# A change to a kernel

A Trainium2 kernel in raw Bass. Each change is traced through the code before it is run; then its result is given, and at the end why.

## The inputs

From the reference program:

~~~python
D_MODEL = 1024
BATCH = 1
SEQ = 256
DEPTH = 1
DEC_BATCH = 1
DEC_SEQ = 1024
PAST_LEN = 128
D_MIX = D_MODEL
POOL_WIDTH = D_MIX // 2
POOL_WINDOWS = (2, 4, 8, 16)
POOL_GROUP = POOL_WIDTH // len(POOL_WINDOWS)
MLSTM_WIDTH = D_MIX - POOL_WIDTH
MLSTM_HEADS = 4
MLSTM_HEAD_DIM = MLSTM_WIDTH // MLSTM_HEADS
CHUNK = 128
N_GATE_COLS = 4 * MLSTM_HEADS
OFF_POOL = 0
OFF_Q = OFF_POOL + POOL_WIDTH
OFF_K = OFF_Q + MLSTM_WIDTH
OFF_V = OFF_K + MLSTM_WIDTH
OFF_O = OFF_V + MLSTM_WIDTH
OFF_G = OFF_O + MLSTM_WIDTH
P_IN = OFF_G + N_GATE_COLS
N_GROUPS = 4
EXPERTS_PER_GROUP = 8
N_EXPERTS = N_GROUPS * EXPERTS_PER_GROUP
TOP_K_INNER = 2
D_EXPERT = D_MODEL // 2
MOE_BLOCK = 128
EPS = 1e-6
kernel_name = "hymba_pool_mlstm_hmoe_encoder"
_drawn_inputs = setup_inputs
def setup_inputs(seed: int = 0) -> dict:
    key = jax.random.key(seed)
    ks = jax.random.split(key, 20)
    f32 = jnp.float32
    nrm = lambda k, shape, s: jax.random.normal(k, shape, f32) * s
    H = MLSTM_HEADS
    i_bias = nrm(ks[6], (DEPTH, 2 * H), 0.1)
    f_bias = jnp.tile(jnp.linspace(3.0, 6.0, H, dtype=f32), 2)[None, :] + nrm(ks[7], (DEPTH, 2 * H), 0.1)
    return {
        "x_prompt": nrm(ks[0], (BATCH, SEQ, D_MODEL), 1.0),
        "x_sample": nrm(ks[1], (DEC_BATCH, DEC_SEQ, D_MODEL), 1.0),
        "norm1_g": 1.0 + nrm(ks[2], (DEPTH, D_MODEL), 0.05),
        "w_in": nrm(ks[3], (DEPTH, D_MODEL, P_IN), D_MODEL ** -0.5),
        "pool_w": nrm(ks[4], (DEPTH, len(POOL_WINDOWS), POOL_GROUP, POOL_GROUP), POOL_GROUP ** -0.5),
        "pool_scale": 1.0 + nrm(ks[5], (DEPTH, POOL_WIDTH), 0.1),
        "gate_b": jnp.concatenate([i_bias, f_bias], axis=-1),
        "head_norm_g": 1.0 + nrm(ks[8], (DEPTH, MLSTM_WIDTH), 0.05),
        "w_out": nrm(ks[9], (DEPTH, D_MIX, D_MODEL), D_MIX ** -0.5),
        "norm2_g": 1.0 + nrm(ks[10], (DEPTH, D_MODEL), 0.05),
        "router_group_w": nrm(ks[11], (DEPTH, D_MODEL, N_GROUPS), D_MODEL ** -0.5),
        "router_group_b": nrm(ks[12], (DEPTH, N_GROUPS), 0.01),
        "router_expert_w": nrm(ks[13], (DEPTH, D_MODEL, N_GROUPS, EXPERTS_PER_GROUP), D_MODEL ** -0.5),
        "router_expert_b": nrm(ks[14], (DEPTH, N_GROUPS, EXPERTS_PER_GROUP), 0.01),
        "expert_w_gate": nrm(ks[15], (DEPTH, N_EXPERTS, D_MODEL, D_EXPERT), D_MODEL ** -0.5),
        "expert_w_up": nrm(ks[16], (DEPTH, N_EXPERTS, D_MODEL, D_EXPERT), D_MODEL ** -0.5),
        "expert_w_down": nrm(ks[17], (DEPTH, N_EXPERTS, D_EXPERT, D_MODEL), D_EXPERT ** -0.5),
        "final_norm_g": 1.0 + nrm(ks[18], (D_MODEL,), 0.05),
    }
def setup_inputs(seed=0):
    import zlib
    import numpy as np
    out = dict(_drawn_inputs(seed))
    spreads = {}
    factors = {'router_group_b': 3.399, 'router_expert_b': 3.554}
    for name, (base, spread) in spreads.items():
        noise = np.random.default_rng([zlib.crc32(name.encode()), seed]).standard_normal(out[name].shape)
        drawn = base * np.exp(spread * noise) if base else spread * noise
        out[name] = __import__('jax').numpy.asarray(drawn.astype(out[name].dtype))
    for name, factor in factors.items():
        out[name] = (out[name] * factor).astype(out[name].dtype)
    return out
~~~

## The kernel

This version passes the check below. Parts that the changes do not touch are left out, as marked.

~~~python
from contextlib import ExitStack
import numpy as np
import concourse.bass as bass
from concourse import mybir
F32 = mybir.dt.float32
F32R = mybir.dt.float32r
BF16 = mybir.dt.bfloat16
I32 = mybir.dt.int32
ALU = mybir.AluOpType
ACT = mybir.ActivationFunctionType
AX = mybir.AxisListType
P = 128
KB = 1024
EPS = 1e-6
MASKED = -1e30
def build(nc, x_prompt, x_sample, norm1_g, w_in, pool_w, pool_scale, gate_b, head_norm_g, w_out,
          norm2_g, router_group_w, router_group_b, router_expert_w, router_expert_b,
          expert_w_gate, expert_w_up, expert_w_down, final_norm_g, y_prompt, y_sample):
    S0, D = x_prompt.shape[1:]
    S1 = x_sample.shape[1]
    T = S0 + S1
    NT = T // P
    C0 = S0 // P
    KD = D // P
    NG = pool_w.shape[1]
    WINDOWS = (2, 4, 8, 16)
    H = head_norm_g.shape[1] // P
    PW, MW = NG * P, H * P
    GR = router_group_w.shape[2]
    EPG = router_expert_w.shape[3]
    E = GR * EPG
    F = expert_w_gate.shape[3]
    KF = F // P
    NL = GR + E
    CAP = T
# ... lines 36 to 42 stand in the diff
    rows_dram = nc.dram_tensor("gate_rows", (NT, H // 2, 4, 2, P), F32).ap()
    units_dram = nc.dram_tensor("mlstm_units", (NT, H // 2, P, 5, 2, P), F32).ap()
# ... lines 45 to 48 left out
    def at(name, off, shape, dt):
        return nc.alloc_sbuf_tensor_at(name, shape, dt, offset=off)
    def const(name, shape, dt=F32):
        size = int(np.prod(shape[1:])) * (2 if dt == BF16 else 4)
        off = top[0]
        top[0] += (size + 31) // 32 * 32
        return at(name, off, shape, dt)
    ident = const("ident", [P, P])
# ... lines 57 to 70 left out
    rowval = const("rowval", [P, 2, NT], I32)
# ... lines 72 to 77 left out
    slot_i = const("slot_i", [P, NT, 2], I32)
    ROWS = top[0]
    inter_rows = const("inter_rows", [P, T])
    negm_rows = const("negm_rows", [P, T])
    mixf = at("mixf", ROWS, [P, 2, KD, P], F32)
    rt = at("rt", ROWS + 8 * KB, [P, 512], F32)
    sentinel = at("sentinel", ROWS, [80, E * CAP // 80], I32)
    mprev = const("mprev", [64, NT])
    mlast = const("mlast", [64, NT])
    rgs = const("rgs", [P, NT, GR])
# ... lines 88 to 94 stand in the diff
    xT_lo = at("xT_lo", X0 + 40 * KB, [P, KD, T], F32R)
    W0 = X0 + 80 * KB
    w_hi = at("w_hi", W0, [P, 4, KD, P], F32R)
    w_lo = at("w_lo", W0 + 16 * KB, [P, 4, KD, P], F32R)
    w_st = at("w_st", W0 + 32 * KB, [P, 2, KD, P], F32)
    Q0 = W0 + 40 * KB
# ... lines 101 to 111 left out
    g1_b = at("g1_b", A0 + 20 * KB, [P, D], F32)
# ... lines 113 to 117 left out
    END = V0 + 8 * KB
# ... lines 119 to 133 left out
    N_FAR = 4
# ... lines 135 to 143 left out
    def cbuf(name, shape, dt=F32):
# ... lines 145 to 151 left out
    x1 = at("x1", END - 4 * NT * D, [P, NT, D], F32)
    g2_b = at("g2_b", X0 + 72 * KB, [P, D], F32)
# ... lines 154 to 157 left out
    def mbuf(name, shape, dt=F32):
# ... lines 159 to 161 left out
    NST, NRG = 12, 6
    gx = mbuf("gx", [P, 2, D])
    yo = mbuf("yo", [P, 2, D])
    sg = mbuf("sg", [P, F])
    hh = mbuf("hh", [P, F])
    e_st = mbuf("e_st", [P, NST, 2, 512])
# ... lines 168 to 172 left out
    ht_lo = mbuf("ht_lo", [P, 2, KF, P], F32R)
    rows_to = mbuf("rows_to", [P, NT * E + 1], I32)
# ... lines 175 to 183 stand in the diff
    ctx = ExitStack()
    with ctx:
# ... lines 186 to 192 stand in the diff
        small_done, first_load = sem("small_done"), sem("first_load")
        pool_step, consts_done, bias_zero, edges_done, gate_slot_zero = (
            sem(n) for n in ("pool_step", "consts_done", "bias_zero", "edges_done", "gate_slot_zero"))
        sq_done, root_done, xn_done, xt_ready, xhi_done, xlo_done = (
            sem(n) for n in ("sq_done", "root_done", "xn_done", "xt_ready", "xhi_done", "xlo_done"))
        pads_zero, whi_done, wlo_done, proj_ready, act_took, gates_took, v_took = (
            sem(n) for n in ("pads_zero", "whi_done", "wlo_done", "proj_ready", "act_took", "gates_took", "v_took"))
        pooled, mixer_ready, ev_full = sem("pooled"), sem("mixer_ready"), sem("ev_full")
        g_abs, g_exp, g_ln, rows_ready, turned, dec_ready, cols_done, v_ones, inter_done, rows_out = (
            sem(n) for n in ("g_abs", "g_exp", "g_ln", "rows_ready", "turned", "dec_ready", "cols_done", "v_ones",
                             "inter_done", "rows_out"))
        blk_in = [sem(f"blk_in{i}") for i in range(5)]
        blk_out = [sem(f"blk_out{i}") for i in range(5)]
        masked, kq_ready, wgt_done, s_done = (sem(n) for n in ("masked", "kq_ready", "wgt_done", "s_done"))
        tile_in = [sem(f"tile_in{i}") for i in range(NT)]
        num_ready, kv_ready, rdn_done, state_done, h_done = (
            sem(n) for n in ("num_ready", "kv_ready", "rdn_done", "state_done", "h_done"))
# ... lines 210 to 216 stand in the diff
                             "mixhi_done", "mixlo_done"))
        out_ready, x1_done, x1root_done, xn2_done, x1T_ready, x1T_done, logits_ready, logits_taken = (
            sem(n) for n in ("out_ready", "x1_done", "x1root_done", "xn2_done", "x1T_ready", "x1T_done", "logits_ready",
                             "logits_taken"))
        xn2_out = [sem(f"xn2_out{i}") for i in range(2)]
        list_out = [sem(f"list_out{i}") for i in range(2)]
        chosen_done, rank_ready, slots_done, count_ready, rounds_done, wexp_done = (
            sem(n) for n in ("chosen_done", "rank_ready", "slots_done", "count_ready", "rounds_done", "wexp_done"))
        e_load = [sem(f"e_load{i}") for i in range(NST)]
        first_rows, later_rows = sem("first_rows"), sem("later_rows")
        gx_load = [sem(f"gx_load{i}") for i in range(2)]
        ehi_done, elo_done, piece_used, no_row, gx_zero, ext_ready, exhi_done, exlo_done = (
            sem(n) for n in ("ehi_done", "elo_done", "piece_used", "no_row", "gx_zero",
                             "ext_ready", "exhi_done", "exlo_done"))
        sg_done, h_ready, ht_ready, hthi_done, htlo_done, y_left, y_right, row_picked, row_placed = (
# ... lines 232 to 238 stand in the diff
        U, G, U_LAST, O, K, Q, VV = 0, NG - 1, NG, NG + 1, NG + 1 + H, NG + 1 + 2 * H, NG + 1 + 3 * H
# ... lines 240 to 291 left out
            return step not in (C0 - 1, NT - 1)
        def states_kept(n):
            return sum(carries(m // 2) for m in range(n))
        def unit_sem(n):
            return n if n < N_FAR else N_FAR + (n - N_FAR) % 4
        def unit_signals(n):
            return 32 if n < N_FAR else 16
        def units_signalled(i, upto=NU):
            return sum(unit_signals(n) for n in range(upto) if unit_sem(n) == i)
        def complete_after(t):
            return 2 * (C0 if t < C0 else max(t, NT - 1 + C0 - t) + 1)
        order = sorted(range(NT), key=complete_after)
# ... lines 304 to 325 left out
        def slot_loads(i, b):
            return 8 * i + 16 - 8 * b
# ... lines 328 to 332 left out
        def gu_piece(i, c):
            if isinstance(i, int) and i == 0:
                return c, c, c % NRG, 1
            return 12 * i - 4 + c, (8 + c) % NST, (2 + c) % NRG, i + c // 4
# ... lines 337 to 341 left out
        def _(sp):
            def slice_in(m):
# ... lines 344 to 353 left out
                c = COL[first] + (m - first) * P
# ... lines 355 to 361 stand in the diff
                (wpool[:, :, :], pool_w[0].rearrange("g c e -> c g e")),
# ... lines 363 to 366 left out
                (g2_cols[:, :], norm2_g[0].rearrange("(p k) -> p k", k=KD)),
                (rbias[:, 0:GR], router_group_b[0:1, :].broadcast_to([P, GR])),
                (rbias[:, GR:NL], router_expert_b[0:1].rearrange("a g e -> a (g e)").broadcast_to([P, E])),
            ):
                sp.dma_start(dst, src).then_inc(consts_in, 16)
# ... lines 372 to 387 left out
            def block_in(i):
# ... lines 389 to 399 left out
                rows = rows_dram[ck, pair, :, :, :]
                for tile, first, stop in stages[st]:
                    n = min(stop, 4) - first
                    sp.dma_start(tile[:, 0:n, :, :].rearrange("p j h n -> p (j h n)"),
                                 rows[first:first + n, :, :].rearrange("j h n -> (j h n)").unsqueeze(0)
                                 .broadcast_to([P, n * 2 * P])).then_inc(blk_in[st], 16)
# ... lines 406 to 412 left out
            def unit_load(n):
                step, d, ck = unit(n)
                if n >= N_FAR + 4:
                    sp.wait_ge(num_ready, n - 3)
                    wait(sp, kv_ready, states_kept(n - 3))
                arrived = tile_in[unit_sem(n)]
                first, stop = (WGT_B, KEY_B + 1) if d else (WGT_F, QI_F + 1)
                parts = 2 * (stop - first)
                src = units_dram[ck, :, :, first:stop, :, :].rearrange("b p j h n -> p b (j h) n")
                if n < N_FAR:
                    for pair in range(H // 2):
                        t = 2 * n + pair
                        sp.dma_start(first_units[:, 0:parts, t * P:(t + 1) * P], src[:, pair, :, :]).then_inc(arrived, 16)
                    return
                sp.dma_start(units[(n - N_FAR) % 4][:, :, 0:parts, :], src).then_inc(arrived, 16)
# ... lines 428 to 480 left out
                        mixer_in(i)
# ... lines 482 to 488 stand in the diff
                x_again(i)
            def piece_in(piece, src, d2):
                number, slot, _, _ = piece
                wait(sp, elo_done, number - NST + 1)
                dst = e_st[:, slot, :, :]
# ... lines 494 to 524 left out
            n_half = load_half_steps(sp)
            with sp.Fori(2, n_half) as j:
                step(2 * j)
                step(2 * j + 1)
# ... lines 529 to 542 stand in the diff
        def _(pool):
            def x_in_tile(t):
# ... lines 545 to 550 left out
            pool.memset(ident[:, :], 0.0).then_inc(pool_step, 1)
# ... lines 552 to 571 left out
            pool.iota(rowval[:, :, :], pattern=[[T, 2], [P, NT]], base=0, channel_multiplier=1).then_inc(consts_done, 1)
            pool.iota(sentinel[:, :], pattern=[[0, E * CAP // 80 // P], [1, P]], base=2 * T,
                      channel_multiplier=0).then_inc(pool_step, 1)
            pool.iota(ramp_i[:, 0:EPG], pattern=[[-1, EPG]], base=EPG, channel_multiplier=0).then_inc(pool_step, 1)
            pool.iota(ramp_i[:, EPG:EPG + E], pattern=[[1, E]], base=0, channel_multiplier=0).then_inc(pool_step, 1)
# ... lines 577 to 589 stand in the diff
                    logw = stage_part(stage_of(i), WGT_B if d else WGT_F)
                    ins = pool.affine_select(out=logw, in_=logw, compare_op=ALU.is_ge, fill=MASKED, base=0,
                                             pattern=[[0, 2], [sign, P]], channel_multiplier=-sign)
                ins.then_inc(masked, 1)
            def entries_out(i):
                pool.wait_ge(slots_done, i + 1)
                for k in range(2):
                    pool.indirect_dma_start(
                        out=list_dram, out_offset=bass.IndirectOffsetOnAxis(ap=slot_i[:, i, k:k + 1], axis=0),
                        in_=rowval[:, k, order[i]:order[i] + 1], in_offset=None).then_inc(list_out[i % 2], 16)
# ... lines 600 to 611 left out
            def rows_in(i, b):
                wait(pool, ext_ready, i - 1)
# ... lines 614 to 619 stand in the diff
                    rows = row_of[:, b:b + 1]
                pool.indirect_dma_start(
                    out=gx[:, b, :], out_offset=None, in_=xn2_dram,
                    in_offset=bass.IndirectOffsetOnAxis(ap=rows, axis=0),
                    bounds_check=2 * T - 1, oob_is_err=False).then_inc(gx_load[b], 16)
            def rows_out(i, b):
                pool.wait_ge(y_left, i + 1)
                pool.wait_ge(y_right, i + 1)
                pool.tensor_copy(row_to[:, b:b + 1], rows_to[:, bass.ds(i, 1)]).then_inc(row_placed, 1)
                pool.wait_ge(row_placed, i + 1)
                pool.sem_inc(pool_past, 1)
# ... lines 631 to 655 stand in the diff
                (a_hi, a_lo), (b_hi, b_lo) = a, b
                pe.matmul(out, a_hi, b_hi, start=start, stop=False)
                pe.matmul(out, a_hi, b_lo, start=False, stop=False)
                return pe.matmul(out, a_lo, b_hi, start=False, stop=stop)
            def one_row(row):
                return ident[0:64, row:row + 1].broadcast_to([64, P])
            def x_transposes(t):
# ... lines 663 to 665 left out
                for k in range(KD):
                    last = pe.transpose(psum[:, 4 + 2 * (t % 2) + k // 4, (k % 4) * P:(k % 4 + 1) * P],
# ... lines 668 to 673 left out
            def mix_pooled(g):
# ... lines 675 to 677 left out
                for s in range(len(SEGS)):
# ... lines 679 to 684 left out
                    for col, seq, m in parts:
                        first = pos[seq] + a + col - (S0 if seq else 0)
                        last = pe.matmul(out[:, col:col + m], wpool[:, g, :], u_ext[:, g, first:first + m],
# ... lines 688 to 706 left out
            for n, (kind, m, s) in enumerate(proj):
# ... lines 708 to 711 left out
                for k in range(KD):
                    last = product3(psum[:, n % 4, 0:length], (w_hi[:, m % 4, k, :], w_lo[:, m % 4, k, :]),
# ... lines 714 to 721 left out
                if kind == "o" and n + 1 < NPROJ and proj[n + 1][0] == "k":
                    pe.wait_ge(ev_full, place["a", NG - 1, 2] + 1)
                    pe.wait_ge(rows_ready, 1)
                    for c in range(NT):
                        for kind, row in enumerate((g_m, g_i, g_b)):
                            o = (c % 3) * 108 + kind * 36
                            last = pe.transpose(psum[:, 4 + c // 3, o:o + 36], row[0:36, c * P:(c + 1) * P],
                                                ident[0:36, 0:36])
                    last.then_inc(turned, 1)
                    for r in range(2 * H):
                        last = pe.matmul(psum[:, 7, 256 + r * NT:256 + (r + 1) * NT], one_row(32 * (r // H) + r % H), mlast[:, :],
                                         start=True, stop=True)
                    last.then_inc(dec_ready, 1)
            for t in range(NT):
# ... lines 736 to 741 left out
                for k in range(KD):
                    tok = slice(t * P, (t + 1) * P)
                    last = product3(psum[:, n % 4, :], (xT_hi[:, k, tok], xT_lo[:, k, tok]),
                                    (w_hi[:, :, k, :], w_lo[:, :, k, :]), k == 0, k == KD - 1)
                last.then_inc(proj_ready, 1)
            def unit_rows(n):
                step, d, ck = unit(n)
                pe.wait_ge(tile_in[unit_sem(n)], units_signalled(unit_sem(n), n + 1))
                if n >= 2:
                    pe.wait_ge(h_done, n - 1)
                    wait(pe, state_done, states_kept(n - 1))
                for h in range(H):
# ... lines 754 to 756 left out
                    last = pe.matmul(out, unit_part(n, h), v[:, ck, h, :], start=from_zero(step), stop=True)
                last.then_inc(num_ready, 1)
                for h in range(H):
                    keys = unit_part(n, 2 * H + h) if d else kT[:, h, ck * P:(ck + 1) * P]
                    if carries(step):
                        last = pe.matmul(psum[:, 4 * (n % 2) + 2 + h // 2, (h % 2) * (P + 1):(h % 2 + 1) * (P + 1)],
# ... lines 763 to 765 left out
            def h_transposes(i):
# ... lines 767 to 769 left out
                for k in range(H):
                    last = pe.transpose(psum[:, 4 if i else 2, k * P:(k + 1) * P],
# ... lines 772 to 844 left out
            def ex_transposes(i, b):
                pe.wait_ge(gx_load[b], slot_loads(i, b))
                wait(pe, exlo_done, i)
                for k in range(KD):
                    last = pe.transpose(psum[:, 2 + k // 4, (k % 4) * P:(k % 4 + 1) * P], gx[:, b, k:D:KD], ident[:, :])
                last.then_inc(ext_ready, 1)
            def gate_up(i, b):
                pe.wait_ge(exlo_done, i + 1)
                wait(pe, h_ready, i)
                for c in range(8):
                    number, _, r, _ = gu_piece(i, c)
                    pe.wait_ge(elo_done, number + 1)
                    for kk in range(2):
                        k = 2 * (c // 2) + kk
                        last = product3(psum[:, c % 2, :], (ex_hi[:, b, k, :], ex_lo[:, b, k, :]),
                                        (e_hi[:, r, kk, :], e_lo[:, r, kk, :]), k == 0, k == KD - 1)
                    last.then_inc(piece_used, 1)
            def down(piece, i, b, turned=None):
# ... lines 863 to 865 left out
                for c in range(4):
                    number, _, r, _ = piece(c)
                    pe.wait_ge(elo_done, number + 1)
                    for half in range(2):
                        last = product3(psum[:, 4 + half, :], (ht_hi[:, b, c, :], ht_lo[:, b, c, :]),
                                        (e_hi[:, r, half, :], e_lo[:, r, half, :]), c == 0, c == 3)
                    last.then_inc(piece_used, 1)
                    if turned is not None and c == 1:
                        h_turn(turned)
            def h_turn(i):
                pe.wait_ge(h_ready, i + 1)
                for k in range(KF):
                    last = pe.transpose(psum[:, 6, k * P:(k + 1) * P], hh[:, k:F:KF], ident[:, :])
                last.then_inc(ht_ready, 1)
            def step(i, b):
                gate_up(i, b)
# ... lines 882 to 887 stand in the diff
            step(1, 1)
            step(2, 0)
            step(3, 1)
            n_half = load_half_steps(pe)
            with pe.Fori(2, n_half) as j:
# ... lines 893 to 897 left out
        def _(act):
            steps = [0]
            def link(ins):
                steps[0] += 1
                ins.then_inc(act_step, 1)
                act.wait_ge(act_step, steps[0])
# ... lines 904 to 1146 left out
            n_half = load_half_steps(act)
# ... lines 1148 to 1150 left out
            last_i = 2 * n_half - 1
            for c in range(4):
                hi_part(last_piece(last_i, c))
                if c == 0:
# ... lines 1155 to 1164 stand in the diff
        def _(dve):
            steps = [0]
            def link(ins):
                steps[0] += 1
                ins.then_inc(dve_step, 1)
                dve.wait_ge(dve_step, steps[0])
            def w_part(m):
                dve.wait_ge(whi_done, m + 1)
                dve.tensor_tensor(w_lo[:, m % 4, :, :], w_st[:, m % 2, :, :], w_hi[:, m % 4, :, :].bitcast(F32),
                                  ALU.subtract).then_inc(wlo_done, 1)
            def x_part(t):
                dve.wait_ge(xhi_done, t + 1)
                b = 4 + 2 * (t % 2)
                for half in range(2):
                    k = slice(4 * half, 4 * half + 4)
                    ins = dve.tensor_tensor(xT_lo[:, k, t * P:(t + 1) * P],
                                            psum[:, b + half, :].rearrange("p (k n) -> p k n", k=4),
                                            xT_hi[:, k, t * P:(t + 1) * P].bitcast(F32), ALU.subtract)
                ins.then_inc(xlo_done, 1)
            dve.memset(epsc[:, :], EPS)
            dve.memset(onec[:, :], 1.0).then_inc(small_done, 1)
# ... lines 1186 to 1192 stand in the diff
                if t >= 2:
                    dve.wait_ge(xt_ready, t - 1)
                dve.scalar_tensor_tensor(out=xn[:, t % 2, :], in0=x_in[:, t % 3, :], scalar=stat[:, 1, t:t + 1],
                                         in1=g1_b[:, :], op0=ALU.mult, op1=ALU.mult).then_inc(xn_done, 1)
# ... lines 1197 to 1260 left out
            def gate_rows_stabilised():
# ... lines 1262 to 1267 left out
                for a, b in ((0, S0), (S0, T)):
                    ins = dve.tensor_tensor_scan(g_m[:, a:b], g_b[:, a:b], g_e[:, a:b], 0.0, ALU.add, ALU.max)
                link(ins)
                m_end = ends(g_m)
# ... lines 1272 to 1278 stand in the diff
                                              op0=ALU.mult, op1=ALU.subtract))
                link(dve.tensor_tensor(chunked(g_f), chunked(g_e), per_chunk(mlast), ALU.subtract))
# ... lines 1281 to 1284 left out
                dve.tensor_tensor(mlast[:, :], mprev[:, :], mlast[:, :], ALU.subtract).then_inc(rows_ready, 1)
# ... lines 1286 to 1396 left out
            def residual(i):
# ... lines 1398 to 1400 left out
                x1_t = x1[:, t, :].rearrange("p (a n) -> p a n", a=2)
                dve.tensor_tensor(x1_t, x1_t, two(2 * b), ALU.add).then_inc(x1_done, 1)
            def second_norm(i):
                b, t = i % 2, order[i]
                dve.wait_ge(x1root_done, i + 1)
                link(dve.reciprocal(stat[:, 3, i:i + 1], stat[:, 3, i:i + 1]))
# ... lines 1407 to 1413 stand in the diff
            gtop, gr, etop, er, etop2 = (rt[:, 52 + i:53 + i] for i in range(5))
            eq, oh_g, oh_e = rt[:, 60:68], rt[:, 68:72], rt[:, 72:88]
            esel, esel2 = rt[:, 88:96], rt[:, 96:104]
            emask, both, prod, rank = rt[:, 128:160], rt[:, 160:224], rt[:, 224:288], rt[:, 288:320]
            slot_f = rt[:, 320:322]
# ... lines 1419 to 1465 left out
            for t in range(NT + 1):
# ... lines 1467 to 1478 left out
                if t + 4 < NT:
# ... lines 1480 to 1496 stand in the diff
                    k = slice(4 * half, 4 * half + 4)
                    ins = dve.tensor_tensor(ex_lo[:, b, k, :], psum[:, 2 + half, :].rearrange("p (k n) -> p k n", k=4),
                                            ex_hi[:, b, k, :].bitcast(F32), ALU.subtract)
                ins.then_inc(exlo_done, 1)
            def ht_lo_part(i, b):
                dve.wait_ge(hthi_done, i + 1)
                dve.tensor_tensor(ht_lo[:, b, :, :], psum[:, 6, :].rearrange("p (k n) -> p k n", k=KF),
                                  ht_hi[:, b, :, :].bitcast(F32), ALU.subtract).then_inc(htlo_done, 1)
            def y_half(i, b, whole):
# ... lines 1506 to 1515 stand in the diff
                if not split:
                    lo_part(gu_piece(i, 2))
                if not isinstance(i, int) or i >= 2:
                    y_half(i - 2, b, down_piece(i - 1, 3)[0] + 1)
                for c in range(max(split, 3), 8):
# ... lines 1521 to 1527 stand in the diff
                lo_part(gu_piece(0, c))
            dve.memset(rows_to[:, NT * E:NT * E + 1], 2 * T).then_inc(no_row, 1)
            for c in range(2, 6):
                if c == 5:
# ... lines 1532 to 1545 stand in the diff
            with dve.Fori(2, n_half) as j:
                step(2 * j, 0)
                step(2 * j + 1, 1)
            last_i = 2 * n_half - 1
            for c in range(4):
                lo_part(last_piece(last_i, c))
# ... lines 1552 to 1575 stand in the diff
def kernel(**inputs):
    import numpy as _np
# ... lines 1578 to 1591 left out
~~~

## The check

Each version is built for the chip and then run in the instruction-level simulator with its race detector on. The run must end, and the outputs must be finite and agree with the reference within bounds. A version can fail by a data race, a semaphore race, a deadlock, NaN or inf, wrong values, a read of memory that it has not written, or a refusal by the build. The simulator fills memory that was never written with NaN and refuses most reads of bytes that still belong to an earlier tile.

## Change 1, to the kernel above

~~~diff
--- before.py
+++ after.py
@@ -36,7 +36,9 @@
     SEGS = [(0, 512), (512, 512), (1024, 256)]
     assert (NT, KD, NG, H, KF, E) == (10, 8, 4, 4, 4, 32) and D == 1024
     xn2_dram = nc.dram_tensor("xn2_scratch", (2 * T, D), F32).ap()
-    y_dram = nc.dram_tensor("expert_rows", (2 * T + P, D), F32).ap()
+    w_dram = nc.dram_tensor("entry_weights", (2 * T, 1), F32).ap()
+    last_dram = nc.dram_tensor("last_expert_rows", (P, D), F32).ap()
+    y_dram = nc.dram_tensor("expert_rows", (2 * T, D), F32).ap()
     list_dram = nc.dram_tensor("row_lists", (CAP * E, 1), I32).ap()
     pooled_dram = nc.dram_tensor("pooledT", (PW, T), F32).ap()
     ogate_dram = nc.dram_tensor("ogateT", (MW, T), F32).ap()
@@ -88,7 +90,7 @@
     rd21 = const("rd21", [P, NT])
     wts = const("wts", [P, 4, NT])
     chosen = const("chosen", [P, NT, E], BF16)
-    half_steps = const("half_steps", [1, 4], I32)
+    half_steps = const("half_steps", [P, 4], I32)
     R0 = (top[0] + 63) // 64 * 64
     X0 = R0
     xT_hi = at("xT_hi", X0, [P, KD, T], F32R)
@@ -175,9 +177,14 @@
     row_of = mbuf("row_of", [P, 2], I32)
     row_to = mbuf("row_to", [P, 2], I32)
     assert m_off[0] <= END - 4 * NT * D
-    gf_b = at("gf_b", X0, [P, D], F32)
-    f_y = at("f_y", X0 + 4 * KB, [P, NT, 2, D], F32)
-    f_sq = at("f_sq", X0 + (4 + 8 * NT) * KB, [P, D], F32)
+    w_rows = at("w_rows", ROWS, [2 * NT, P], F32)
+    w_row = at("w_row", ROWS + KB, [P, 2], F32)
+    slot_e = at("slot_e", ROWS + KB + 64, [P, NT, 2], I32)
+    in_last = at("in_last", ROWS + KB + 192, [P, NT, 2], F32)
+    last_key = at("last_key", ROWS + KB + 320, [P, NT, 2], F32)
+    last_min = at("last_min", ROWS + KB + 448, [P, NT], F32)
+    rest_rows = at("rest_rows", ROWS + KB + 512, [P, NT, 2], I32)
+    last_rows = at("last_rows", ROWS + KB + 640, [P, NT], I32)
     psum = nc.alloc_psum_tensor("psum", [P, 8, 512], F32)
     def two(i):
         return psum[:, i:i + 2, :]
@@ -186,7 +193,7 @@
         ctx.enter_context(nc.allow_non_contiguous_dma(reason="one word to a partition"))
         def sem(name):
             return ctx.enter_context(nc.semaphore(name))
-        consts_in, g1_in, list_set, rw_done = sem("consts_in"), sem("g1_in"), sem("list_set"), sem("rw_done")
+        consts_in, norms_in, table_set, rw_done = sem("consts_in"), sem("norms_in"), sem("table_set"), sem("rw_done")
         x_load = [sem(f"x_load{i}") for i in range(3)]
         w_load = [sem(f"w_load{i}") for i in range(2)]
         ev_out = [sem(f"ev_out{i}") for i in range(4)]
@@ -210,7 +217,6 @@
         wo_load = [sem(f"wo_load{i}") for i in range(2)]
         wohi_done, wolo_done = sem("wohi_done"), sem("wolo_done")
         c_in = [sem(f"c_in{i}") for i in range(2)]
-        g2_in = sem("g2_in")
         xc_in = [sem(f"xc_in{i}") for i in range(2)]
         hsum_done, hss_done, hroot_done, hrecip_done, hn_done, hT_ready, mixf_done, mixhi_done, mixlo_done = (
             sem(n) for n in ("hsum_done", "hss_done", "hroot_done", "hrecip_done", "hn_done", "hT_ready", "mixf_done",
@@ -232,7 +238,9 @@
             sem(n) for n in ("sg_done", "h_ready", "ht_ready", "hthi_done", "htlo_done", "y_left", "y_right",
                              "row_picked", "row_placed"))
         y_out = [sem(f"y_out{i}") for i in range(2)]
-        f_out, gf_in, f_sum, f_root, f_done = sem("f_out"), sem("gf_in"), sem("f_sum"), sem("f_root"), sem("f_done")
+        f_out, f_root, f_done = sem("f_out"), sem("f_root"), sem("f_done")
+        weights_step = sem("weights_step")
+        factor_in = [sem(f"factor_in{i}") for i in range(2)]
         pool_past = sem("pool_past")
         dve_step, act_step = sem("dve_step"), sem("act_step")
         block = ctx.enter_context(nc.Block())
@@ -355,7 +363,7 @@
                 sp.dma_start(w_st[:, m % 2, :, :],
                              w_in[0, :, c:c + P].rearrange("(p k) n -> p k n", k=KD)).then_inc(w_load[m % 2], 16)
             sp.dma_start(x_in[:, 0, :], tokens(0, x_prompt, x_sample)).then_inc(first_load, 16)
-            sp.dma_start(g1_b[:, :], norm1_g[0:1, :].broadcast_to([P, D])).then_inc(g1_in, 16)
+            sp.dma_start(g1_b[:, :], norm1_g[0:1, :].broadcast_to([P, D])).then_inc(norms_in, 16)
             slice_in(0)
             slice_in(1)
             for dst, src in (
@@ -482,7 +490,7 @@
             sp.wait_ge(h_done, NU)
             sp.wait_ge(state_done, states_kept(NU))
             x_again(0)
-            sp.dma_start(g2_b[:, :], norm2_g[0:1, :].broadcast_to([P, D])).then_inc(g2_in, 16)
+            sp.dma_start(g2_b[:, :], norm2_g[0:1, :].broadcast_to([P, D])).then_inc(norms_in, 16)
             x_again(1)
             for i in range(2, NT):
                 mixer_in(i)
@@ -529,14 +537,14 @@
             last = 2 * n_half - 1
             for c in range(4):
                 down_in(last_piece(last, c), last, c)
-            for b in range(2):
-                sp.wait_ge(y_out[b], 16 * n_half)
-            sp.dma_start(gf_b[:, :], final_norm_g.rearrange("(a d) -> a d", a=1).broadcast_to([P, D])).then_inc(gf_in, 16)
-            for t in range(NT):
-                for k in range(2):
-                    sp.dma_start(f_y[:, t, k, :], y_dram[k * T + t * P:k * T + (t + 1) * P, :]).then_inc(tile_in[t], 16)
-            for t in range(NT):
-                sp.wait_ge(f_done, t + 1)
+            sp.wait_ge(elo_done, gu_piece(last, 4)[0] + 1)
+            sp.dma_start(e_st[:, gu_piece(0, 0)[1], :, :].rearrange("p a n -> p (a n)"),
+                         final_norm_g.rearrange("(a d) -> a d", a=1).broadcast_to([P, D])).then_inc(norms_in, 16)
+            sp.wait_ge(y_left, last + 1)
+            sp.wait_ge(y_right, last + 1)
+            sp.dma_start(last_dram[:, :], yo[:, 1, :]).then_inc(y_out[1], 16)
+            for i, t in enumerate(order):
+                sp.wait_ge(f_done, i + 1)
                 sp.dma_start(tokens(t, y_prompt, y_sample), x1[:, t, :]).then_inc(f_out, 16)
             sp.wait_ge(f_out, 16 * NT)
         @block.gpsimd
@@ -577,13 +585,13 @@
             pool.wait_ge(pool_step, 6)
             pool.tensor_copy(ramp[:, :], ramp_i[:, 0:EPG]).then_inc(consts_done, 1)
             pool.tensor_copy(ebase[:, :], ramp_i[:, EPG:EPG + E]).then_inc(consts_done, 1)
-            pool.dma_start(list_dram.rearrange("(q n) a -> q (n a)", q=80), sentinel[:, :]).then_inc(list_set, 16)
+            pool.dma_start(list_dram.rearrange("(q n) a -> q (n a)", q=80), sentinel[:, :]).then_inc(table_set, 16)
             for i, (kind, c, s) in enumerate(ring):
                 a, n = SEGS[s]
                 dram = ogate_dram if kind == "o" else pooled_dram
                 pool.wait_ge(ev_full, i + 1)
                 pool.dma_start(dram[c * P:(c + 1) * P, a:a + n], ev[:, i % 4, 0:n]).then_inc(ev_out[i % 4], 16)
-            pool.wait_ge(list_set, 16)
+            pool.wait_ge(table_set, 16)
             for i in range(NB):
                 pool.wait_ge(blk_in[stage_of(i)], stage_signals(stage_of(i), i + 1))
                 for d, sign in enumerate((1, -1)):
@@ -614,6 +622,8 @@
                 if isinstance(i, int):
                     rows = rows_to[:, i:i + 1]
                 else:
+                    pool.wait_ge(factor_in[b], slot_loads(i - 2, b))
+                    pool.sem_inc(pool_past, 1)
                     pool.tensor_copy(row_of[:, b:b + 1], rows_to[:, bass.ds(i, 1)]).then_inc(row_picked, 1)
                     pool.wait_ge(row_picked, i - 4)
                     pool.sem_inc(pool_past, 1)
@@ -631,25 +641,66 @@
                 pool.indirect_dma_start(
                     out=y_dram, out_offset=bass.IndirectOffsetOnAxis(ap=row_to[:, b:b + 1], axis=0),
                     in_=yo[:, b, :], in_offset=None, bounds_check=2 * T - 1, oob_is_err=False).then_inc(y_out[b], 16)
+            def weights_in(i, b):
+                rows = rows_to[:, i:i + 1] if isinstance(i, int) else row_of[:, b:b + 1]
+                pool.indirect_dma_start(
+                    out=w_row[:, b:b + 1], out_offset=None, in_=w_dram,
+                    in_offset=bass.IndirectOffsetOnAxis(ap=rows, axis=0),
+                    bounds_check=2 * T - 1, oob_is_err=False).then_inc(factor_in[b], 16)
+            def add_rows(i, rows, earlier, table):
+                arrived = tile_in[order[i]]
+                if earlier:
+                    pool.wait_ge(arrived, units_signalled(order[i]) + 16 * earlier)
+                pool.indirect_dma_start(
+                    out=x1[:, order[i], :], out_offset=None, in_=table,
+                    in_offset=bass.IndirectOffsetOnAxis(ap=rows, axis=0), compute_op=ALU.add,
+                    bounds_check=table.shape[0] - 1, oob_is_err=False).then_inc(arrived, 16)
             pool.wait_ge(gx_zero, 1)
             pool.wait_ge(first_rows, 16)
             rows_in(0, 0)
             rows_in(1, 1)
+            pool.wait_ge(weights_step, 3)
+            pool.dma_start(w_dram.rearrange("(q p) a -> q (p a)", p=P), w_rows[:, :]).then_inc(table_set, 16)
             pool.wait_ge(no_row, 1)
             pool.wait_ge(later_rows, 16)
             rows_in(2, 0)
+            pool.wait_ge(table_set, 32)
+            weights_in(0, 0)
+            weights_in(1, 1)
             rows_in(3, 1)
             rows_out(0, 0)
+            weights_in(2, 0)
+            weights_in(3, 1)
             rows_in(4, 0)
             rows_out(1, 1)
+            weights_in(4, 0)
             n_half = load_half_steps(pool)
             with pool.Fori(2, n_half) as j:
                 rows_in(2 * j + 1, 1)
                 rows_out(2 * j - 2, 0)
+                weights_in(2 * j + 1, 1)
                 rows_in(2 * j + 2, 0)
                 rows_out(2 * j - 1, 1)
+                weights_in(2 * j + 2, 0)
             rows_out(2 * n_half - 2, 0)
-            rows_out(2 * n_half - 1, 1)
+            pool.tensor_copy(row_to[:, 1:2], rows_to[:, bass.ds(2 * n_half - 1, 1)]).then_inc(row_placed, 1)
+            pool.wait_ge(row_placed, 2 * n_half)
+            pool.sem_inc(pool_past, 1)
+            pool.indirect_dma_start(
+                out=y_dram, out_offset=bass.IndirectOffsetOnAxis(ap=row_to[:, 1:2], axis=0),
+                in_=yo[:, 0, :], in_offset=None, bounds_check=2 * T - 1, oob_is_err=False).then_inc(y_out[0], 16)
+            pool.wait_ge(weights_step, 4)
+            pool.wait_ge(y_out[1], 16 * n_half - 16)
+            pool.sem_inc(pool_past, 1)
+            pool.wait_ge(y_out[0], 16 * n_half + 16)
+            pool.sem_inc(pool_past, 1)
+            for k in range(2):
+                for i in range(NT):
+                    add_rows(i, rest_rows[:, i, k:k + 1], k, y_dram)
+            pool.wait_ge(y_out[1], 16 * n_half)
+            pool.sem_inc(pool_past, 1)
+            for i in range(NT):
+                add_rows(i, last_rows[:, i:i + 1], 2, last_dram)
         @block.tensor
         def _(pe):
             def product3(out, a, b, start, stop):
@@ -882,6 +933,9 @@
                 ex_transposes(i + 1, 1 - b)
                 down(lambda c: down_piece(i, c), i - 1, 1 - b, turned=i)
             ex_transposes(0, 0)
+            pe.wait_ge(weights_step, 1)
+            pe.transpose(psum[0:2 * NT, 7, 0:P], wts[:, 0:2, :].rearrange("p k t -> p (k t)"),
+                         ident[:, :]).then_inc(weights_step, 1)
             gate_up(0, 0)
             ex_transposes(1, 1)
             h_turn(0)
@@ -1155,10 +1209,11 @@
                     y_half(last_i - 1, 0, down_piece(last_i, 3)[0] + 1)
             y_half(last_i, 1, last_piece(last_i, 3)[0] + 1)
             for t in range(NT):
-                act.wait_ge(f_sum, t + 1)
+                act.wait_ge(tile_in[order[t]], units_signalled(order[t]) + 48)
                 if t >= 1:
                     act.wait_ge(f_root, t)
-                link(act.activation(f_sq[:, :], x1[:, t, :], ACT.Square, accum_out=wts[:, 2, t:t + 1]))
+                link(act.activation(e_st[:, gu_piece(0, 1)[1], :, :].rearrange("p a n -> p (a n)"), x1[:, order[t], :], ACT.Square,
+                                    accum_out=wts[:, 2, t:t + 1]))
                 act.activation(wts[:, 3, t:t + 1], wts[:, 2, t:t + 1], ACT.Sqrt, bias=epsc[:, :],
                                scale=1.0 / D).then_inc(f_root, 1)
         @block.vector
@@ -1186,7 +1241,7 @@
             for first, width in ((0, 8), (pos[0] + S0, 8), (pos[1] + S1, 8)):
                 ins = dve.memset(u_ext[:, :, first:first + width], 0.0)
             ins.then_inc(pads_zero, 1)
-            dve.wait_ge(g1_in, 16)
+            dve.wait_ge(norms_in, 16)
             for t in range(NT):
                 dve.wait_ge(root_done, t + 2)
                 link(dve.reciprocal(stat[:, 1, t:t + 1], stat[:, 1, t:t + 1]))
@@ -1272,7 +1327,7 @@
                 for a, b in ((0, C0), (C0, NT)):
                     dve.tensor_tensor(mprev[:, a + 1:b], m_end[:, a:b - 1], b_end[:, a:b - 1], ALU.add)
                 link(dve.tensor_copy(mlast[:, :], m_end))
-                dve.wait_ge(list_set, 16)
+                dve.wait_ge(table_set, 16)
                 by_direction(lambda r, o, i: dve.tensor_scalar(negm_rows[r, o], g_m[r, i], -1.0, None, ALU.mult))
                 dve.tensor_tensor(chunked(g_i), per_chunk(mprev), chunked(g_m), ALU.subtract)
                 link(dve.scalar_tensor_tensor(out=g_b[:, :], in0=g_f[:, :], scalar=-1.0, in1=g_m[:, :],
@@ -1407,7 +1462,7 @@
                 if i >= 2:
                     dve.wait_ge(xn2_out[b], 32 * (i // 2))
                 if i == 0:
-                    dve.wait_ge(g2_in, 16)
+                    dve.wait_ge(norms_in, 32)
                 dve.scalar_tensor_tensor(out=xn2[:, b, :], in0=x1[:, t, :], scalar=stat[:, 3, i:i + 1],
                                          in1=g2_b[:, :], op0=ALU.mult, op1=ALU.mult).then_inc(xn2_done, 1)
             lg, el = rt[:, 16:16 + GR], rt[:, 16 + GR:16 + NL]
@@ -1480,17 +1535,38 @@
                     head_reciprocal(t + 4, t + 4, t + 5)
             list_rows(NT - 1)
             dve.wait_ge(count_ready, 1)
-            link(dve.tensor_reduce(rt[0:1, 330:331], psum[0:1, 7, 128:128 + E], AX.X, ALU.max))
-            link(dve.tensor_scalar(half_steps[0:1, 1:2], rt[0:1, 330:331], -1.0, None, ALU.add))
-            link(dve.tensor_scalar(half_steps[0:1, 2:3], half_steps[0:1, 1:2], 7, None, ALU.logical_shift_right))
-            dve.tensor_scalar(half_steps[0:1, 0:1], half_steps[0:1, 2:3], 4, None,
+            link(dve.tensor_reduce(rt[:, 330:331], psum[:, 7, 128:128 + E], AX.X, ALU.max))
+            link(dve.tensor_scalar(half_steps[:, 1:2], rt[:, 330:331], -1.0, None, ALU.add))
+            link(dve.tensor_scalar(half_steps[:, 2:3], half_steps[:, 1:2], 7, None, ALU.logical_shift_right))
+            dve.tensor_scalar(half_steps[:, 0:1], half_steps[:, 2:3], 4, None,
                               ALU.logical_shift_left).then_inc(rounds_done, 1)
             dve.wait_ge(wexp_done, 1)
             dve.tensor_scalar(wts[:, 1, :], rd21[:, :], 1.0, None, ALU.add)
             link(dve.tensor_reduce(wts[:, 0, :], rgs[:, :, :], AX.X, ALU.add))
             link(dve.tensor_tensor(wts[:, 2, :], wts[:, 0, :], wts[:, 1, :], ALU.mult))
             link(dve.reciprocal(wts[:, 0, :], wts[:, 2, :]))
-            link(dve.tensor_tensor(wts[:, 1, :], wts[:, 0, :], rd21[:, :], ALU.mult))
+            dve.tensor_tensor(wts[:, 1, :], wts[:, 0, :], rd21[:, :], ALU.mult).then_inc(weights_step, 1)
+            link(dve.memset(w_row[:, :], 0.0))
+            def weights_out():
+                dve.wait_ge(weights_step, 2)
+                dve.tensor_copy(w_rows[:, :], psum[0:2 * NT, 7, 0:P]).then_inc(weights_step, 1)
+            def entry_tables():
+                first_slot = rt[:, 331:332]
+                dve.tensor_scalar(first_slot, half_steps[:, 2:3], float(E * P), None, ALU.mult)
+                link(dve.tensor_scalar(slot_e[:, :, :], slot_i[:, :, :], E - 1, None, ALU.bitwise_and))
+                link(dve.tensor_scalar(last_key[:, :, :], slot_e[:, :, :], float(E - 1), None, ALU.is_equal))
+                link(dve.scalar_tensor_tensor(out=in_last[:, :, :], in0=slot_i[:, :, :], scalar=first_slot,
+                                              in1=last_key[:, :, :], op0=ALU.is_ge, op1=ALU.mult))
+                for i in range(NT):
+                    entries = rowval[:, :, order[i]]
+                    dve.scalar_tensor_tensor(out=rest_rows[:, i, :], in0=in_last[:, i, :], scalar=2.0 * T, in1=entries,
+                                             op0=ALU.mult, op1=ALU.add)
+                link(dve.tensor_scalar(last_key[:, :, :], slot_i[:, :, :], first_slot, float(E - 1), ALU.subtract,
+                                       ALU.subtract))
+                link(dve.tensor_scalar(last_key[:, :, :], last_key[:, :, :], 1.0 / E, -2.0 * T, ALU.mult, ALU.add))
+                link(dve.tensor_tensor(last_key[:, :, :], last_key[:, :, :], in_last[:, :, :], ALU.mult))
+                link(dve.tensor_reduce(last_min[:, :], last_key[:, :, :], AX.X, ALU.min))
+                dve.tensor_scalar(last_rows[:, :], last_min[:, :], 2.0 * T, None, ALU.add).then_inc(weights_step, 1)
             def ex_lo_part(i, b):
                 dve.wait_ge(exhi_done, i + 1)
                 for half in range(2):
@@ -1506,10 +1582,12 @@
                 dve.wait_ge(piece_used, whole)
                 wait(dve, y_out[b], outs_before(i, b))
                 dve.tensor_copy(yo[:, b, 512:1024], psum[:, 5, :]).then_inc(y_right, 1)
-            def hidden(i):
+            def hidden(i, b):
                 dve.wait_ge(sg_done, i + 1)
+                dve.wait_ge(factor_in[b], slot_loads(i, b))
                 wait(dve, ht_ready, i)
-                dve.tensor_tensor(hh[:, :], psum[:, 1, :], sg[:, :], ALU.mult).then_inc(h_ready, 1)
+                dve.scalar_tensor_tensor(out=hh[:, :], in0=psum[:, 1, :], scalar=w_row[:, b:b + 1], in1=sg[:, :],
+                                         op0=ALU.mult, op1=ALU.mult).then_inc(h_ready, 1)
             def step(i, b, split=0):
                 for c in range(split, 2):
                     lo_part(gu_piece(i, c))
@@ -1521,7 +1599,7 @@
                     lo_part(gu_piece(i, c))
                 for c in range(4):
                     lo_part(down_piece(i, c))
-                hidden(i)
+                hidden(i, b)
                 ex_lo_part(i + 1, 1 - b)
                 ht_lo_part(i, b)
             for c in range(2):
@@ -1532,14 +1610,16 @@
                     dve.wait_ge(xn2_out[0], 32 * (NT // 2))
                 lo_part(gu_piece(0, c))
             ex_lo_part(0, 0)
+            weights_out()
             for c in range(6, 8):
                 lo_part(gu_piece(0, c))
             for c in range(4):
                 lo_part(gu_piece(1, c))
-            hidden(0)
+            hidden(0, 0)
             ex_lo_part(1, 1)
             ht_lo_part(0, 0)
             step(1, 1, split=4)
+            entry_tables()
             step(2, 0)
             step(3, 1)
             n_half = load_half_steps(dve)
@@ -1552,24 +1632,17 @@
                 if c == 0:
                     y_half(last_i - 1, 0, down_piece(last_i, 3)[0] + 1)
             y_half(last_i, 1, last_piece(last_i, 3)[0] + 1)
-            def final_sum(t):
-                dve.wait_ge(tile_in[t], 32 + units_signalled(t))
-                link(dve.scalar_tensor_tensor(out=x1[:, t, :], in0=f_y[:, t, 0, :], scalar=wts[:, 0, t:t + 1],
-                                              in1=x1[:, t, :], op0=ALU.mult, op1=ALU.add))
-                dve.scalar_tensor_tensor(out=x1[:, t, :], in0=f_y[:, t, 1, :], scalar=wts[:, 1, t:t + 1],
-                                         in1=x1[:, t, :], op0=ALU.mult, op1=ALU.add).then_inc(f_sum, 1)
             def final_norm(t):
                 dve.wait_ge(f_root, t + 1)
                 link(dve.reciprocal(wts[:, 3, t:t + 1], wts[:, 3, t:t + 1]))
                 if t == 0:
-                    dve.wait_ge(gf_in, 16)
-                dve.scalar_tensor_tensor(out=x1[:, t, :], in0=x1[:, t, :], scalar=wts[:, 3, t:t + 1],
-                                         in1=gf_b[:, :], op0=ALU.mult, op1=ALU.mult).then_inc(f_done, 1)
-            for t in range(NT + 1):
-                if t < NT:
-                    final_sum(t)
-                if t >= 1:
-                    final_norm(t - 1)
+                    dve.wait_ge(norms_in, 48)
+                x1_t = x1[:, order[t], :]
+                dve.scalar_tensor_tensor(out=x1_t, in0=x1_t, scalar=wts[:, 3, t:t + 1],
+                                         in1=e_st[:, gu_piece(0, 0)[1], :, :].rearrange("p a n -> p (a n)"),
+                                         op0=ALU.mult, op1=ALU.mult).then_inc(f_done, 1)
+            for t in range(NT):
+                final_norm(t)
 _INS = ["x_prompt", "x_sample", "norm1_g", "w_in", "pool_w", "pool_scale", "gate_b", "head_norm_g", "w_out",
         "norm2_g", "router_group_w", "router_group_b", "router_expert_w", "router_expert_b",
         "expert_w_gate", "expert_w_up", "expert_w_down", "final_norm_g"]
~~~

### Trace

1. Hunks in diff order.
   - DRAM: adds `w_dram`, `last_dram`; `y_dram` loses P rows. `half_steps` becomes [P, 4].
   - SBUF: `gf_b`, `f_y`, `f_sq` go; eight small tables are placed from ROWS.
   - Semaphores: `norms_in`, `table_set`, `weights_step`, `factor_in` appear; `g2_in`, `gf_in`, `f_sum` go.
   - SP tail: final gain goes into `e_st` slot 0, `yo[:, 1]` into `last_dram`, and outputs follow `order`.
   - Pool: `weights_in`, `add_rows`, and a new tail that re-uses `row_to[:, 1:2]`.
   - PE: one transpose into bank 7. ACT: square from `x1` into `e_st` slot 1.
   - DVE: wider `half_steps`, `weights_out`, `entry_tables`, weighted `hidden`, no `final_sum`.

2. Placement. From ROWS, `w_rows` takes 512 bytes, `w_row` starts at 1024, `slot_e` runs 1088–1168, `in_last` 1216–1296, `last_key` 1344–1424, `last_min` 1472–1512, `rest_rows` 1536–1616, `last_rows` 1664–1704. None overlap, and `rt` starts at 8 KB. The older owner `mixf` is finished with before `count_ready`. `half_steps` still pads to 32 bytes.

3. Does reading `psum[:, 7, 128:160]` on all partitions find written data? The count matmul is left out, so its output height is not printed. Nothing printed shows a one-row output.

4. Weight table. `wts[:, 0:2, :]` is [128, 20]; its transpose gives row k*10+t, so `w_dram` row k*T+t*P+p, equal to `rowval`. `weights_step` goes 1 (DVE), 2 (PE after 1), 3 (DVE after 2), 4 (DVE). Each waiter has one meaning. PE transposes after `ex_transposes(0, 0)` and DVE waits after `ex_lo_part(0, 0)`: no cycle. Bank 7 passes DVE, PE, DVE under these waits.

5. Weight loads. `slot_loads` gives 16 for steps 0 and 1, 32 for 2 and 3, 48 for 4. Pool issues weights 0 and 1 before `rows_in(3, 1)`, so `hidden(0)` and `hidden(1)` proceed. `weights_in(2, 0)` follows `rows_out(0, 0)`, which waits `y_right` 1, set in DVE step 2 after `hidden(0)` and `hidden(1)`; overwriting `w_row` is ordered for 2 and 3. `hidden(2)` stands after that `y_half`, so there is no deadlock. For j=2: `weights_in(5, 1)` follows `rows_out(2, 0)`, hence `hidden(3)`. `rows_in(7, 1)` waits `factor_in[1]` 48 before `row_of[:, 1]` changes. At the end `weights_in(2n, 0)` follows `rows_out(2n-3)`, hence `hidden(2n-2)`; its rows are sentinels. `w_row` was zeroed first, so skipped rows stay finite.

6. Tables. `ebase` is iota 0..31, so slot = rank*32+e and `slot & 31` is the expert. `first_slot` = (rounds-1)*4096. For slot = first_slot+32*5+31: key = (191-31)/32 - 2560 = -2555, times 1, plus 2560 = 5, the partition in the last step. Otherwise the minimum is 0 and the row is 2560, beyond 127, so it is skipped. `rest_rows` adds 2560 for such an entry, beyond 2559. A token's two experts differ, so only one entry can be in the last step. Each dependent DVE step is linked, `first_slot` being followed by two links before use.

7. Merged semaphores. `norms_in` 16, 32, 48 come from SP at points far apart; the second DMA follows mixer waits, the third the last pieces. `table_set` reaches 32 only after `weights_step` 3, past DVE's wait for 16.

8. Scratch in `e_st`. `gu_piece(last, 4)` has slot (8+4)%12 = 0, and SP waits for its `elo_done`. Slot 1 is piece 5; ACT reaches it only after the Pool adds. No later printed gate/up piece takes slot 0 or 1.

9. Accumulation. The Trainium skill's DMA page warns that an accumulating DMA needs the earlier one's semaphore. Per tile, `add_rows` waits base+16 and base+32, and ACT waits base+48: closed. `y_out[0]` totals 16n+16; `y_out[1]` reaches 16n-16 from scatters, and SP's 16 come only after the last `y_half`, which waits for the earlier scatter through `outs_before`. The waits have one meaning each.

10. Pool tail. In `rows_out(i, b)`, `y_left` and `y_right` ≥ i+1 imply that `y_half(i)` ran, and that waited for `y_out[b]` of step i-2; so the copy into `row_to[:, b]` followed the earlier scatter. The tail drops those waits: after `rows_out(2n-2, 0)` comes `pool.tensor_copy(row_to[:, 1:2], ...)` directly. Is scatter 2n-3, whose offsets are `row_to[:, 1:2]`, known complete? `rows_out(2n-2)` waits for 2n-1, covering `y_half(2n-2)`, which waits only for `y_out[0]`. `y_half(2n-1)`, which waits for `y_out[1]`, is not waited for here. `pool.wait_ge(y_out[1], 16 * n_half - 16)` stands after the copy. With n=16, scatter 29 brings `y_out[1]` to 240, and nothing requires 240 before the overwrite.

11. Could Pool queue order close it? The skill's GPSIMD page says that consecutive Pool instructions are not a barrier between Q7 cores and asks for a wait on the producer's completion semaphore between them. Descriptors are made by a pair of Q7 cores, while the copy is spread over eight. No printed line orders the offset read before the copy. If the offsets are taken wholly at issue, the long wait for y hides it; otherwise it is an unordered read and write. `rows_in` gained exactly such a wait for `row_of`.

12. The dummy scatter from `yo[:, 0]` writes finite, wrong rows into last-step entries, which `rest_rows` skips; values are unaffected.

13. Weighing: arithmetic, counts and progress close. What stays open is the overwrite of `row_to[:, 1:2]` without scatter 2n-3's completion, on every schedule unordered. The forecast is a data race, tempered by how the offset read of an indirect DMA may be attributed.

Verdict before the run: it fails with a data race (chance of passing: 46 in 100).

### Result

The version failed with a data race.

~~~text
RaceCondition: Single-core race (core 0)
WRITE(row_to_145) without proper synchronization with prior op READ(row_to_145) that updates y_out1 to 240, but this WRITE only waited on y_out1 >= 224.
Prior Instruction I-1273 :  PL DMACopy out=[dt.float32@expert_rows_set:[[1024, 2560], [1, 1024]]] in=[dt.float32@yo_133_set+1024:[[2048, 128], [1, 1024]], dt.int32@row_to_145_set+1:[[2, 128], [1, 1]], R[Pool_val_2559_1271]] queue=qPoolDynamic mode=Copy oob_is_err=False cce_op=AluOpType.bypass single_packet=False ant_dge_precooked=False  update:S[y_out1]+=16
Current Instruction I-1301 :  PL TensorCopy out=[dt.int32@row_to_145_set+1:[[2, 128], [1, 1]]] in=[dt.int32@rows_to_143_set:R[Pool_tmp_1304][[321, 128], [1, 1]]]  update:S[row_placed]++1
~~~

## Trying a fix

Step 10 found it. Scatter 29, `I-1273`, reads `row_to[:, 1:2]` and brings `y_out1` to 240; the tail copy `I-1301` overwrites that column knowing only 224. The wait for `16 * n_half - 16`, 240 at n=16, must precede the copy.

~~~diff
--- before.py
+++ after.py
@@ -684,4 +684,6 @@
                 weights_in(2 * j + 2, 0)
             rows_out(2 * n_half - 2, 0)
+            pool.wait_ge(y_out[1], 16 * n_half - 16)
+            pool.sem_inc(pool_past, 1)
             pool.tensor_copy(row_to[:, 1:2], rows_to[:, bass.ds(2 * n_half - 1, 1)]).then_inc(row_placed, 1)
             pool.wait_ge(row_placed, 2 * n_half)
@@ -691,6 +693,4 @@
                 in_=yo[:, 0, :], in_offset=None, bounds_check=2 * T - 1, oob_is_err=False).then_inc(y_out[0], 16)
             pool.wait_ge(weights_step, 4)
-            pool.wait_ge(y_out[1], 16 * n_half - 16)
-            pool.sem_inc(pool_past, 1)
             pool.wait_ge(y_out[0], 16 * n_half + 16)
             pool.sem_inc(pool_past, 1)
~~~

The odd scatters up to 2n-3 supply exactly 16n-16, and all are issued before the moved wait, so it neither blocks for ever nor lets the copy pass scatter 29. SP's increment comes after the last `y_half`, which likely waits for the same 240. Counts and the waits before `add_rows` are unchanged. The remaining risk is a fault later in the tail, among the accumulating gathers or the final norm, that the race stopped the run from reaching. Chance of passing: 77 in 100.

The patched version stopped with an error in the simulator.

~~~text
RuntimeError: Attempt to update semaphore #160 tile_in0 in software dma but it must start at 0 and instead its value is 32
~~~

### A second try, on top of the first

The first try's cause was right: the race on `row_to` is gone, and a second fault that it hid now shows. A semaphore must be 0 at the first software DMA that updates it. `tile_in0` stands at 32 because the SP loads of `unit_load` raised it (`unit_signals(0)` is 32); `add_rows` then gives it a Pool DMA, which the change introduced. All ten `tile_in` waits lean on this. Counting the printed declarations on from `#160` puts `act_step` at about 253 of 256, so ten new semaphores do not fit. `table_set` is raised only by Pool from 0 and stands at 32: it can count whole rounds of ten adds, to 192, 352 and 512. The same mixture, in the other order, stands at SP's increment of `y_out[1]`; `f_out`, which only SP raises, can carry that one.

~~~diff
--- before.py
+++ after.py
@@ -543,9 +543,9 @@
             sp.wait_ge(y_left, last + 1)
             sp.wait_ge(y_right, last + 1)
-            sp.dma_start(last_dram[:, :], yo[:, 1, :]).then_inc(y_out[1], 16)
+            sp.dma_start(last_dram[:, :], yo[:, 1, :]).then_inc(f_out, 16)
             for i, t in enumerate(order):
                 sp.wait_ge(f_done, i + 1)
                 sp.dma_start(tokens(t, y_prompt, y_sample), x1[:, t, :]).then_inc(f_out, 16)
-            sp.wait_ge(f_out, 16 * NT)
+            sp.wait_ge(f_out, 16 * NT + 16)
         @block.gpsimd
         def _(pool):
@@ -648,12 +648,9 @@
                     in_offset=bass.IndirectOffsetOnAxis(ap=rows, axis=0),
                     bounds_check=2 * T - 1, oob_is_err=False).then_inc(factor_in[b], 16)
-            def add_rows(i, rows, earlier, table):
-                arrived = tile_in[order[i]]
-                if earlier:
-                    pool.wait_ge(arrived, units_signalled(order[i]) + 16 * earlier)
+            def add_rows(i, rows, table):
                 pool.indirect_dma_start(
                     out=x1[:, order[i], :], out_offset=None, in_=table,
                     in_offset=bass.IndirectOffsetOnAxis(ap=rows, axis=0), compute_op=ALU.add,
-                    bounds_check=table.shape[0] - 1, oob_is_err=False).then_inc(arrived, 16)
+                    bounds_check=table.shape[0] - 1, oob_is_err=False).then_inc(table_set, 16)
             pool.wait_ge(gx_zero, 1)
             pool.wait_ge(first_rows, 16)
@@ -696,10 +693,12 @@
             pool.sem_inc(pool_past, 1)
             for k in range(2):
+                if k:
+                    pool.wait_ge(table_set, 32 + 16 * NT)
                 for i in range(NT):
-                    add_rows(i, rest_rows[:, i, k:k + 1], k, y_dram)
-            pool.wait_ge(y_out[1], 16 * n_half)
-            pool.sem_inc(pool_past, 1)
+                    add_rows(i, rest_rows[:, i, k:k + 1], y_dram)
+            pool.wait_ge(table_set, 32 + 32 * NT)
+            pool.wait_ge(f_out, 16)
             for i in range(NT):
-                add_rows(i, last_rows[:, i:i + 1], 2, last_dram)
+                add_rows(i, last_rows[:, i:i + 1], last_dram)
         @block.tensor
         def _(pe):
@@ -1210,5 +1209,5 @@
             y_half(last_i, 1, last_piece(last_i, 3)[0] + 1)
             for t in range(NT):
-                act.wait_ge(tile_in[order[t]], units_signalled(order[t]) + 48)
+                act.wait_ge(table_set, 32 + 48 * NT)
                 if t >= 1:
                     act.wait_ge(f_root, t)
~~~

Each round of adds now completes before the next begins, so no two accumulate into a tile at once, and ACT reads after 512. Earlier waiters on `table_set` precede the adds through `weights_step` 4. The output DMAs raise `f_out` only after Pool has passed 16, so that wait keeps one meaning, and no waiting cycle appears. The risk is what still lies unseen behind the abort: out-of-range rows in the accumulating gathers, and the values themselves. Chance of passing: 76 in 100.

The patched version passed the check.

The run confirms both causes as far as the check goes; the patched version was not run on a chip. It adds more order than needed: ten tiles move in rounds, giving up the per-tile chains and ACT's per-tile start. "All ten" is false: `unit_sem` yields only 0 to 7. That ten semaphores "do not fit" went untested, and the move to `f_out` is not proven necessary. The `y_out` wait in `y_half` is printed, but its count, `outs_before`, is not; the first try's 240 was an inference.

## Why change 1 failed

An indirect DMA's offsets count as being read until its completion semaphore arrives; that rule comes from the race message. Before the change, `rows_out(2 * n_half - 1, 1)` waited for `y_left` and `y_right`, and through the last `y_half` for the earlier odd scatter.

The second rule: a semaphore must stand at 0 when a software DMA first updates it. The simulator states it, and the Trainium skill's page on DMA bandwidth and descriptors asks for a dedicated semaphore that is 0 at first DMA use. Before the change SP alone raised `tile_in` in the printed lines.

On a chip the outcome of the first fault is unclear: consecutive Pool instructions are no barrier between Q7 cores, and nothing shown settles when the offsets are last read.

The trace in hindsight. Step 10 decided the first fault. The wait in `y_half` is printed; the count it waits for, `outs_before`, is left out, and the message's 224 fits it. Step 11's doubt is settled for the checker: the offsets count as read until the scatter completes. For the chip it stays open.

Step 9 compared counts on `tile_in` but did not ask which kind of DMA had raised it before; that second fault appeared only once the race was gone. Step 13's statement that the counts close and that only the overwrite stays open is therefore false. Step 3 and the `mixf` remark in step 2 also rested on left-out lines; the patched version passed with both as they were.

To carry over. When a peeled last trip replaces a helper call, list what each dropped wait proved indirectly, and check that an indirect DMA's offset buffer is not rewritten before that DMA is known to be complete, for instance by a wait on its semaphore or through another engine that has waited for it. When a semaphore is re-used for a software DMA, check that it still stands at 0 at the first such update.
